# Two-layer encoder with attention, recurrence and retention branches over 544 tokens

A Trainium2 kernel in Tile, and a series of changes to it. Each change is traced through the code, then its result is given.

The kernel runs two encoder layers over 512 prompt columns and 32 sample columns, with features on the partitions. Weight chunks come in on the `Q` queue, `S` and `V` split them into high and low parts, and `block` sums three matmuls per weight block and column span in PSUM. Attention, gated recurrence, retention and normalisation are generators that `tick` advances by a clock, so their instructions are interleaved in the code at distances set mostly by `PACE`. Tiles come from tagged pools with a fixed number of slots, such as two for `sc`, one each for `pv` and `tp`, and 13 for `tmp`. The framework derives waits from the reads and writes of these tiles and returns a slot when all reads and writes of its tile are done.

## The inputs

The reference program's inputs, by name, type and shape:

~~~text
x_prompt: float32 [1, 512, 1024]
x_sample: float32 [1, 32, 1024]
p_prompt: float32 [2, 1, 512, 256]
p_sample: float32 [2, 1, 32, 256]
cache_k_a: float32 [2, 1, 256, 8, 64]
cache_v_a: float32 [2, 1, 256, 8, 64]
state_ret: float32 [2, 1, 8, 64, 64]
state_conv: float32 [2, 1, 3, 512]
state_lru: float32 [2, 1, 512]
w_in: float32 [2, 1024, 8192]
rel_table: float32 [2, 8, 257]
gn_gain: float32 [2, 512]
conv_w: float32 [2, 4, 512]
conv_b: float32 [2, 512]
w_gate_a: float32 [2, 8, 64, 64]
b_gate_a: float32 [2, 512]
w_gate_x: float32 [2, 8, 64, 64]
b_gate_x: float32 [2, 512]
lru_lambda: float32 [2, 512]
w_branch: float32 [2, 3, 512, 1024]
w_out: float32 [2, 1024, 1024]
ln_gain: float32 [2, 1024]
ln_bias: float32 [2, 1024]
w_ple: float32 [2, 256, 1024]
w_ple_gate: float32 [2, 1024, 1024]
~~~

## The kernel

This version passes the check below. Parts that the changes do not touch are left out, as marked.

~~~python
from contextlib import ExitStack
import numpy as np
import concourse.bass as bass
import concourse.tile as tile
from concourse import mybir
from concourse._compat import with_exitstack
F32 = mybir.dt.float32
F32R = mybir.dt.float32r
AF = mybir.ActivationFunctionType
ALU = mybir.AluOpType
MUL, ADD, SUB = ALU.mult, ALU.add, ALU.subtract
L = 2
D = 1024
NP, NS = 512, 32
N = NP + NS
H2 = N // 2
SPANS = ((0, 288), (288, N))
MM0 = 512 - SPANS[0][1]
TILES = ((0, 128), (128, 256), (256, 288), (288, 416), (416, N))
TILES_OF = ((0, 1, 2), (3, 4))
PAST = 256
HB = 64
ALPHA = float((2 * L) ** 0.25)
EPS = 1e-5
NEG = -1e30
BRANCH = {"A": 0, "B": 1, "C": 2}
COL0 = {"qa": 0, "ka": 512, "va": 1024, "za": 1536, "qb": 2048, "kb": 2560, "vb": 3072, "zb": 3584,
        "xr": 4096, "zc": 4608, "gA": 5120, "gB": 6144, "gC": 7168}
def layer_units():
    u = [[("pl", f)] for f in range(8)]
    u += [[("xr", 0), ("xr", 1)], [("wg", 0)], [("xr", 2)], [("xr", 3)]]
    u += [[("va", t)] for t in range(4)]
    for t in range(4):
        u += [[("qa", t)], [("ka", t)]]
# ... lines 35 to 39 left out
    u += [[(k, f)] for k in ("wo", "pg") for f in range(8)]
    return u
def blocks_of(kind):
    return 2 if kind == "pl" else 4 if kind[0] == "b" else 8
UNITS = layer_units()
BLOCKS = [(kind, t, k) for g in UNITS for k in range(blocks_of(g[0][0])) for kind, t in g]
NB = len(BLOCKS)
NCH = NB // 8
AT = {k: BLOCKS.index((k, 0, 0)) for k in ("xr", "wg", "pg")}
LEAD = 8
HELD = (6, 2)
WARM = 16
PACE = {
    "turn": 2, "tk": 1, "bc0": 3, "bc1": 4, "x": 5,
    "va0": 5, "va": 3, "step": 8, "attn_end": 17, "at1": 3, "at2": 2, "at3": 3, "sample": 11, "sa1": 4, "sa2": 4,
    "sa3": 3, "lt0": 2, "lt00": 8, "lt1": 8, "lt2": 5, "lt3": 3, "lru0": 3, "lru1": 3, "lru2": 1, "lru3": 3,
    "rope1": 6, "rope2": 5, "rope3": 3, "tok": 2, "kv": 4, "mu": 2, "mu2": 2, "dec": 2, "rs": 2, "y1": 3,
    "y2": 1, "y3": 1, "gn": 8, "gn1": 2, "gn2": 6, "gn3": 2}
VEC = {"va": 0, "tok": 0, "p0": 0, "p1": 0, "pt": 0, "kv": 0, "pv": 1, "yb": 0}
C_ID, C_O64, C_O1K, C_MK = 0, 128, 256, 384
C_COS, C_SIN = 512, 512 + N
C_XQ = C_SIN + N
C_XK = C_XQ + 4 * 128
C_G128, C_G32 = C_XK + 4 * 128, C_XK + 4 * 128 + 4
NC_ = C_G32 + 4
P_CW, P_CB, P_BA, P_BX, P_LAM, P_GN, P_LG, P_LB = 0, 16, 20, 24, 28, 32, 36, 44
P_SC, P_SL = 52, 64
P_S0 = 68
NPAR = P_S0 + 256
def constants():
# ... lines 70 to 77 left out
    c[:, C_COS:C_COS + N] = np.tile(np.cos(ang), (4, 1))
# ... lines 79 to 82 left out
    for h in range(8):
        rows = slice(64 * (h % 2), 64 * (h % 2) + 64)
        p = h // 2
        c[rows, C_XQ + p * 128:C_XQ + (p + 1) * 128] = np.exp(lg[h] * (i + 1.0))[None]
        c[rows, C_XK + p * 128:C_XK + (p + 1) * 128] = np.exp(-lg[h] * (i + 1.0))[None]
        c[rows, C_G128 + p] = np.exp(lg[h] * 128.0)
        c[rows, C_G32 + p] = np.exp(lg[h] * 32.0)
    return c
def bc(ap, dims):
    return bass.AP(ap.tensor, ap.offset, [ap.ap[0], *dims])
@with_exitstack
def encoder(ctx: ExitStack, tc, xT, pT, W, RB, KC, VC, PAR, CST, LGB, o_y, o_k, o_v, o_rp, o_rs, o_cv, o_lr):
    nc = tc.nc
    V, S, G, T, Q = nc.vector, nc.scalar, nc.gpsimd, nc.tensor, nc.sync
    pool = lambda name, bufs, **k: ctx.enter_context(tc.tile_pool(name=name, bufs=bufs, **k))
    cp = pool("cp", 1)
    slab = pool("slab", 15)
    wr = pool("wr", 4)
    wp = pool("wp", LEAD // 2 + 3)
    tp_ = pool("tmp", 13)
    sm = pool("sm", 6)
    qs = pool("qs", 1)
    PS = bass.MemoryType.PSUM
    ps_mm = pool("ps_mm", 2, space=PS)
    ps_sc = pool("ps_sc", 2, space=PS)
    ps_tp = pool("ps_tp", 1, space=PS)
    ps_pv = pool("ps_pv", 1, space=PS)
    def sl(name, dt=F32, shape=(128, 4, N)):
        return slab.tile(list(shape), dt, tag="slab", name=name)
    def tmp(name, shape=(128, N)):
        return tp_.tile(list(shape), F32, tag="tmp", name=name)
    def psum(kind):
        if kind == "mm":
            return ps_mm.tile([128, 1024], F32, tag="mm", name="mm")
        return {"sc": ps_sc, "tp": ps_tp, "pv": ps_pv}[kind].tile([128, 512], F32, tag=kind, name=kind)
    cst = cp.tile([128, NC_], F32, name="cst")
    par = [cp.tile([128, NPAR], F32, name=f"par{l}") for l in range(L)]
    eps = cp.tile([128, 1], F32, name="eps")
    sp = cp.tile([128, 2, L, 4], F32, name="sp")
    zero = cp.tile([128, H2], F32R, name="zero")
    mhalf = cp.tile([128, 3], F32, name="mhalf")
    bst = cp.tile([128, L, 5, 3, 6], F32, name="bst")
    lnst = cp.tile([128, L, 2, 15], F32, name="lnst")
    warm = cp.tile([128, 1], F32, name="warm")
    o64 = cp.tile([128, 128], F32R, name="o64")
# ... lines 128 to 130 left out
    def add(job, delay=1):
        jobs.append([job, clock[0] + delay])
    def tick():
        clock[0] += 1
        stream()
        for j in list(jobs):
            while j[1] <= clock[0]:
                d = next(j[0], None)
                if d is None:
                    jobs.remove(j)
                    break
                j[1] = clock[0] + d
    def need(env, key):
        while key not in env:
            assert jobs, key
            tick()
    raw, parts, held = {}, {}, {}
    at = {"load": 0, "split": 0, "use": 0, "more": 0}
    def load(pieces=1, between=lambda: None):
        c = at["load"]
        while c in held:
            c += 1
        if c < L * NCH:
            t = wr.tile([128, 8, 128], F32, tag="raw", name="raw")
            raw[c] = t
            for k in range(0, 8, 8 // pieces):
                Q.dma_start(out=t[:, k:k + 8 // pieces, :], in_=W[c // NCH, c % NCH, :, k:k + 8 // pieces, :])
                if k == 0:
                    between()
            at["load"] = c + 1
    def split(n, h, lo):
        t = raw[n // 8][:, n % 8:n % 8 + 2]
        S.copy(h, t)
        V.tensor_tensor(lo, t, h.bitcast(F32), SUB)
        parts[n // 2] = (h, lo)
    def hold(n):
        held[n // 8] = sl("held", F32R, (128, 2, 8, 128))
        return [[held[n // 8][:, i, k:k + 2] for i in range(2)] for k in range(0, 8, 2)]
    def stream(lead=LEAD):
        while at["split"] < L * NB and at["split"] <= at["use"] + at["more"] + lead:
            n = at["split"]
            kind, f, k = BLOCKS[n % NB]
            if n // 2 not in parts:
                if kind == "wg" or kind == "pg" and f >= HELD[n // NB]:
                    if n % 8 == 0:
                        at["hold"] = hold(n)
                    h, lo = at["hold"][n % 8 // 2]
                else:
                    h = wp.tile([128, 2, 128], F32R, tag="wh", name="wh")
                    lo = wp.tile([128, 2, 128], F32R, tag="wl", name="wl")
                split(n, h, lo)
                if n % 8 == 6:
                    load()
            at["split"] += 2
    def split_ahead(l):
        for c in range((l + 1) * NCH, (l + 1) * NCH + (AT["xr"] + 16) // 8):
            t = wr.tile([128, 8, 128], F32, tag="raw", name="raw")
            raw[c] = t
            Q.dma_start(out=t, in_=W[c // NCH, c % NCH])
            views = hold(8 * c)
            yield 8
            for i, v in enumerate(views):
                split(8 * c + 2 * i, *v)
                yield 3
    def block(ps, xh, xl, first, last, hfs=(0, 1), n=None):
        if n is None:
            n = at["use"]
            at["use"] += 1
        h, lo = parts[n // 2]
        for i, (w, x) in enumerate(((h, xh), (h, xl), (lo, xh))):
            for hf in hfs:
                a, b = SPANS[hf]
                T.matmul(ps[:, MM0 + a:MM0 + b], lhsT=w[:, n % 2, :], rhs=x[:, a:b],
                         start=first and i == 0, stop=last and i == 2)
    def copy(what, c=0):
        v = VEC[what]
        return V.tensor_copy if v == 1 or v == 2 and c % 2 else S.copy
    def hilo(h, lo, src):
        S.copy(h, src)
        V.tensor_tensor(lo, src, h.bitcast(F32), SUB)
    def busy(n):
        ps = psum("mm")
        for _ in range(n):
            T.matmul(ps[:, :H2], lhsT=zero[:, :128], rhs=zero, start=True, stop=True)
# ... lines 215 to 217 left out
    def ple_load(l):
        pr = sl("pr")
        ple_in[l] = (pr, sl("phl", F32R))
        for k in range(2):
            Q.dma_start(out=pr[:, k], in_=pT[l, :, k])
    def ple_split(l):
        pr, p2 = ple_in[l]
        for k in range(2):
            hilo(p2[:, k], p2[:, 2 + k], pr[:, k])
    V.memset(zero.bitcast(F32), 0.0)
    busy(WARM)
    V.memset(eps, EPS)
    V.memset(mhalf, -0.5)
    V.memset(lnst, 0.0)
    S.copy(warm, eps)
    load(2, lambda: ple_load(0))
    for k in range(0, 8, 2):
        if k < 6:
            load()
        Q.dma_start(out=x0[k // 4][:, k % 4:k % 4 + 2], in_=xT[:, k:k + 2])
    for l in range(L):
        Q.dma_start(out=par[l], in_=PAR[l])
    def decay_rates():
        t = tmp("rates", (128, 5, L, 4))
        lam, ng, e, z, acc = (t[:, i] for i in range(5))
        for l in range(L):
            V.tensor_copy(lam[:, l], par[l][:, P_LAM:P_LAM + 4])
# ... lines 245 to 256 left out
    def layer(l, env, nxt):
        pa = par[l]
        def pcol(c, t):
            return pa[:, c + t:c + t + 1]
        def flip(dst, src, c0, rows, eng):
            tp = psum("tp")
            for t in range(4):
                T.transpose(tp[:rows, t * 128:(t + 1) * 128], src[:, t, c0:c0 + rows], ident)
            eng(dst, tp[:rows])
        def tok_steps(src, tok, toks, d):
            for c in range(5):
                flip(tok[:, c] if c < 4 else toks, src, c * 128, 128 if c < 4 else NS, copy("va" if src is env["VA"] else "tok", c))
                yield d
        def bias_loads(p):
            for j in range(2):
                b = tmp("bias", (128, 512))
                Q.dma_start(out=b, in_=RB[l, 2 * p + j])
                env["bias", p, j] = b
        def va_job():
            tok, toks = sl("vatok", shape=(128, 4, 512)), tmp("vatoks", (NS, 512))
            yield from tok_steps(env["VA"], tok, toks, PACE["va"])
            env["vatok"], env["vatoks"] = tok, toks
        def exps(x, sc, b):
            s = sm.tile([128, 4], F32, tag="sst", name="sst")
            V.tensor_tensor_reduce(out=x, in0=sc, in1=b, scale=-1.0, scalar=3e38, op0=ADD, op1=ALU.min,
                                   accum_out=s[:, 0:1])
            S.activation(x, x, AF.Exp, bias=s[:, 0:1], scale=-1.0, accum_out=s[:, 1:2])
            return x, s
        def norm(x, s):
            V.reciprocal(s[:, 2:3], s[:, 1:2])
            V.tensor_scalar(x, x, s[:, 2:3], None, MUL)
        def attn_job():
            while not all(k in env for k in ("vatok", "gates", ("K", 0))):
                yield 2
            env["ya"] = sl("ya")
            bias_loads(0)
            yield 4
            for p in range(4):
                while ("K", p) not in env:
                    yield 2
                for j in range(2):
                    G.memset(env["bias", p, j][0:64, 448:512], NEG)
                for qs in ((0, 1), (2,), (3,)):
                    if qs[0] == 2 and p < 3:
                        bias_loads(p + 1)
                    add(attn_step(p, qs))
                    yield PACE["step"]
            yield PACE["attn_end"]
            env["ya1"] = True
        def attn_step(p, qs):
            QTh, QTl, KTh, KTl = (env[k] for k in ("QTh", "QTl", "KTh", "KTl"))
            scs, xs, todo = [psum("sc") for _ in range(2)], [], []
            o = 0
            now = [], []
            for j in range(2):
                xs.append(tmp("sx", (128, 512)))
            for i in qs:
                n = (i + 1) * 128
                for k, (q_, k_) in enumerate(((QTh, KTh), (QTl, KTh), (QTh, KTl))):
                    for j in range(2):
                        r = slice(64 * j, 64 * j + 64)
                        T.matmul(scs[j][:, o:o + n], lhsT=q_[r, p, i * 128:i * 128 + 128], rhs=k_[r, p, :n],
                                 start=k == 0, stop=k == 2)
                for j in range(2):
                    now[j].append((xs[j][:, o:o + n], scs[j][:, o:o + n], env["bias", p, j][:, 512 - n:]))
                o += n
            for j in range(2):
                for a in todo:
                    norm(*a)
                todo = [exps(*a) for a in now[j]]
                yield PACE["at1"]
            for a in todo:
                norm(*a)
            yield PACE["at2"]
            for j in range(2):
                tp = psum("tp")
                for c in range(0, o, 128):
                    T.transpose(tp[:, c:c + 128], xs[j][:, c:c + 128], ident)
                copy("p%d" % j)(xs[j][:, :o], tp[:, :o])
                yield PACE["at3"]
            if qs[0] == 0:
                env["pv"] = psum("pv")
            pv = env["pv"]
            o = 0
            for i in qs:
                for kt in range(i + 1):
                    for j in range(2):
                        h = 2 * p + j
                        T.matmul(pv[64 * j:64 * j + 64, i * 128:i * 128 + 128],
                                 lhsT=env["vatok"][:, kt, h * 64:h * 64 + 64], rhs=xs[j][:, o:o + 128],
                                 start=kt == 0, stop=kt == i)
                    o += 128
            if qs[-1] == 3:
                copy("pv")(env["ya"][:, p, :NP], pv)
        def sample_loads():
            t = sl("kvc", shape=(128, 4 * N))
            ks = t[:, :4 * (PAST + NS)].rearrange("p (a b) -> p a b", a=4)
            vc = t[:, 4 * (PAST + NS):].rearrange("p (a b) -> p a b", a=2)
            Q.dma_start(out=ks[:, :, :PAST], in_=KC[l])
            Q.dma_start(out=vc, in_=VC[l])
            V.tensor_copy(ks[:, :, PAST:], env["kn"])
            return ks, vc
        def sample_job():
            ks, vc = sample_loads()
            sb = [tmp("sb", (128, PAST + NS)) for _ in range(2)]
            for h in range(8):
                Q.dma_start(out=sb[h % 2][32 * (h // 2):32 * (h // 2) + 32],
                            in_=RB[l, h, 0:NS, 128:128 + PAST + NS])
            while "ya" not in env:
                yield 2
            yield PACE["sample"]
            xs = []
            for j in range(2):
                r = slice(64 * j, 64 * j + 64)
                sc = psum("sc")
                for p in range(4):
                    T.matmul(sc[32 * p:32 * p + 32, :PAST + NS], lhsT=env["qs"][r, p], rhs=ks[r, p],
                             tile_position=(64 * j, 32 * p))
                xs.append(exps(tmp("sx", (128, PAST + NS)), sc[:, :PAST + NS], sb[j]))
                yield PACE["sa1"]
            for x in xs:
                norm(*x)
            yield PACE["sa2"]
            pts = []
            for j in range(2):
                x = xs[j][0]
                tp = psum("tp")
                for kt in range(3):
                    rows = 128 if kt < 2 else NS
                    T.transpose(tp[:rows, kt * 128:(kt + 1) * 128], x[:, kt * 128:kt * 128 + rows], ident)
                x = tmp("PT", (128, 384))
                copy("pt")(x[:, :256], tp[:, :256])
                copy("pt")(x[:NS, 256:], tp[:NS, 256:384])
                pts.append(x)
                yield PACE["sa3"]
            pv = psum("sc")
            for p in range(4):
                for kt in range(3):
                    rows = 128 if kt < 2 else NS
                    for j in range(2):
                        h = 2 * p + j
                        hs = slice(h * 64, h * 64 + 64)
                        T.matmul(pv[64 * j:64 * j + 64, p * 32:p * 32 + 32],
                                 lhsT=vc[:, kt, hs] if kt < 2 else env["vatoks"][:, hs],
                                 rhs=pts[j][:rows, kt * 128 + p * 32:kt * 128 + p * 32 + 32],
                                 start=kt == 0, stop=kt == 2, tile_position=(0, 64 * j))
            V.tensor_copy(env["ya"][:, :, NP:], pv[:, :128].rearrange("p (a b) -> p a b", a=4))
            env["ya2"] = True
        W547 = NP + 3 + NS
        def lru_tile(t):
            if t == 0:
                env["lru"] = [sl("lru_r"), sl("lru_i"), sl("lru_a")]
            R, I, _ = env["lru"]
            xrp = env["xrp"]
            xc = tmp("xc", (128, W547))
            S.activation(xc, xrp[:, t, 0:W547], AF.Identity, scale=pcol(P_CW, t), bias=pcol(P_CB, t))
            for j in range(1, 4):
                V.scalar_tensor_tensor(xc, xrp[:, t, j:j + W547], pcol(P_CW + 4 * j, t), xc, MUL, ADD)
            yield PACE["lt1"]
            xch, xcl = (tp_.tile([128, W547], F32R, tag="tmp", name="xch") for _ in range(2))
            hilo(xch, xcl, xc)
            yield PACE["lt2"]
            for g in range(2):
                w, lo = ([parts[(l * NB + AT["wg"] + g * 4 + t) // 2][i][:, t % 2] for i in range(2)])
                ps = psum("sc"), psum("pv")
                for i, (wg, x) in enumerate(((w, xch), (w, xcl), (lo, xch))):
                    for p_, c0 in ((ps[0], 0), (ps[1], W547 - 274)):
                        T.matmul(p_[:, :274], lhsT=wg, rhs=x[:, c0:c0 + 274], start=i == 0, stop=i == 2)
                d = (I if g else R)[:, t]
                b_ = pcol(P_BX if g else P_BA, t)
                S.activation(d[:, :274], ps[0][:, :274], AF.Sigmoid, bias=b_)
                S.activation(d[:, 274:NP], ps[1][:, 1:NP - 273], AF.Sigmoid, bias=b_)
                S.activation(d[:, NP:], ps[1][:, 274 - NS:274], AF.Sigmoid, bias=b_)
# ... lines 430 to 435 left out
        def lru_job():
            R, I, A = env["lru"]
# ... lines 438 to 460 left out
        def rope_tile(key, t, x):
            a = env[key][:, t]
            sw = tmp("swap")
            for b in range(0, 128, 64):
                Q.dma_start(out=sw[b:b + 32], in_=a[b + 32:b + 64])
# ... lines 466 to 477 left out
        def ret_job():
            e3 = lambda ap: ap.rearrange("p (h e) -> p h e", e=64)
            while ("KB", 3) not in env or "ya1" not in env or "ya2" not in env:
                yield 2
            KB = env["KB"]
            vt, vts = sl("vbtok", shape=(128, 4, 512)), tmp("vbtoks", (NS, 512))
            yield from tok_steps(env["VB"], vt, vts, PACE["tok"])
            kt, kts = sl("kbtok", shape=(128, 4, 512)), tmp("kbtoks", (NS, 512))
            yield from tok_steps(KB, kt, kts, PACE["tok"])
            kv = sl("kv", shape=(128, 16, 64))
            std = sl("states", shape=(128, 16, 128))
            G.memset(std, 0.0)
            kvs = tmp("kvs", (128, 4, 64))
            for c in range(5):
                ps = psum("sc")
                for p in range(4):
                    for j in range(2):
                        hs = slice((2 * p + j) * 64, (2 * p + j) * 64 + 64)
                        T.matmul(ps[64 * j:64 * j + 64, p * 64:p * 64 + 64],
                                 lhsT=kt[:, c, hs] if c < 4 else kts[:, hs],
                                 rhs=vt[:, c, hs] if c < 4 else vts[:, hs], tile_position=(0, 64 * j))
                copy("kv")(kv[:, 4 * c:4 * c + 4] if c < 4 else kvs, ps[:, :256].rearrange("p (a b) -> p a b", a=4))
                yield PACE["kv"]
            mu = sm.tile([128, 64], F32, tag="mu", name="mu", bufs=1)
            vh = vt.rearrange("p c (h e) -> p (c h) e", e=64)
            for c in range(4):
                V.tensor_reduce(mu[:, 8 * c:8 * c + 8], vh[:, 8 * c:8 * c + 8], mybir.AxisListType.X, ADD)
                yield PACE["mu"]
            V.tensor_reduce(mu[:NS, 32:40], e3(vts), mybir.AxisListType.X, ADD)
            V.tensor_scalar(mu[:, :32], mu[:, :32], 1.0 / 64, None, MUL)
            V.tensor_scalar(mu[:NS, 32:40], mu[:NS, 32:40], 1.0 / 64, None, MUL)
            for c in range(4):
                e = vh[:, 8 * c:8 * c + 8]
                G.tensor_tensor(e, e, bc(mu[:, 8 * c:8 * c + 8], [[1, 8], [0, 64]]), SUB)
                yield PACE["mu2"]
            G.tensor_tensor(e3(vts), e3(vts), bc(mu[:NS, 32:40], [[1, 8], [0, 64]]), SUB)
            yield 2
            g128 = bc(cst[:, C_G128:C_G128 + 4], [[1, 4], [0, 64]])
            s0 = e3(pa[:, P_S0:P_S0 + 256])
            for c in range(4):
                e = kv[:, 4 * c:4 * c + 4]
                if c:
                    V.tensor_tensor(e, e, kv[:, 4 * c - 4:4 * c], ADD)
                V.tensor_tensor(e, e, g128, MUL)
                yield PACE["dec"]
            V.tensor_tensor(kvs, kvs, s0, ADD)
            V.tensor_tensor(kvs, kvs, bc(cst[:, C_G32:C_G32 + 4], [[1, 4], [0, 64]]), MUL)
            yield 3
            Q.dma_start(out=o_rp[l], in_=kv[:, 12:16])
            Q.dma_start(out=o_rs[l], in_=kvs)
            smu = mu[:, 40:56]
            V.tensor_reduce(smu[:, :12], kv[:, :12], mybir.AxisListType.X, ADD)
            V.tensor_reduce(smu[:, 12:], s0, mybir.AxisListType.X, ADD)
            V.tensor_scalar(smu, smu, 1.0 / 64, None, MUL)
            yield 3
            for j in range(2):
                r = slice(64 * j, 64 * j + 64)
                V.tensor_tensor(std[r, :12, 64 * j:64 * j + 64], kv[r, :12], bc(smu[r, :12], [[1, 12], [0, 64]]), SUB)
                V.tensor_tensor(std[r, 12:, 64 * j:64 * j + 64], s0[r], bc(smu[r, 12:], [[1, 4], [0, 64]]), SUB)
            yield 6
            while ("QB", 3) not in env or "ya1" not in env:
                yield 2
            QB = env["QB"]
            mask = cst[:, C_MK:C_MK + 128]
            ins = tmp("ins", (NS, 2, 4, 32))
            for j in range(2):
                r = slice(64 * j, 64 * j + 64)
                sc = psum("sc")
                for p in range(4):
                    T.matmul(sc[:NS, p * 32:p * 32 + 32], lhsT=KB[r, p, NP:], rhs=QB[r, p, NP:],
                             tile_position=(64 * j, 0))
                V.tensor_tensor(ins[:, j], sc[:NS, :128].rearrange("p (a b) -> p a b", a=4),
                                bc(mask[:NS, :NS], [[0, 4], [1, 32]]), MUL)
            yield 2
            for p in range(4):
                inn, scs = [], [psum("sc") for _ in range(2)]
                for c in range(4):
                    cc = slice(c * 128, c * 128 + 128)
                    for j in range(2):
                        r = slice(64 * j, 64 * j + 64)
                        T.matmul(scs[j][:, cc], lhsT=KB[r, p, cc], rhs=QB[r, p, cc])
                for sc in scs:
                    x = tmp("inner", (128, 512))
                    V.tensor_tensor(x.rearrange("p (c i) -> p c i", c=4), sc.rearrange("p (c i) -> p c i", c=4),
                                    bc(mask, [[0, 4], [1, 128]]), MUL)
                    inn.append(x)
                    yield PACE["y1"]
                yield PACE["y2"]
                pv = psum("pv")
                for c in range(4):
                    cc = slice(c * 128, c * 128 + 128)
                    for j in range(2):
                        h = 2 * p + j
                        T.matmul(pv[64 * j:64 * j + 64, cc], lhsT=vt[:, c, h * 64:h * 64 + 64], rhs=inn[j][:, cc],
                                 start=c == 0, stop=False)
                for c in range(1, 4):
                    cc = slice(c * 128, c * 128 + 128)
                    T.matmul(pv[:, cc], lhsT=std[:, (c - 1) * 4 + p], rhs=QB[:, p, cc], start=False, stop=c == 3)
                copy("yb")(QB[:, p, :NP], pv)
                yield PACE["y3"]
            pv = psum("pv")
            for q in range(4):
                for j in range(2):
                    h = 2 * q + j
                    T.matmul(pv[64 * j:64 * j + 64, q * 32:q * 32 + 32], lhsT=vts[:, h * 64:h * 64 + 64],
                             rhs=ins[:, j, q], start=q == 0, stop=False, tile_position=(0, 64 * j))
            for q in range(4):
                T.matmul(pv[:, q * 32:q * 32 + 32], lhsT=std[:, 12 + q], rhs=QB[:, q, NP:], start=False, stop=q == 3)
            S.copy(QB[:, :, NP:], pv[:, :128].rearrange("p (a b) -> p a b", a=4))
            yield 2
            env["yb_"] = QB
            for t in range(4):
                add(group_norm(t), 1 + PACE["gn"] * t)
        def group_norm(t):
            y = env["yb_"][:, t]
            sq = tmp("sq")
            S.activation(sq, y, AF.Square)
            yield PACE["gn1"]
            h, lo = (tp_.tile([128, N], F32R, tag="tmp", name="sqh") for _ in range(2))
            hilo(h, lo, sq)
            yield PACE["gn2"]
            ps = psum("sc"), psum("sc")
            for hf in range(2):
                for i, x in enumerate((h, lo)):
                    T.matmul(ps[hf][:, :H2], lhsT=o64, rhs=x[:, hf * H2:(hf + 1) * H2], start=i == 0, stop=i == 1)
            for hf in range(2):
# ... lines 604 to 613 left out
        def span(hf):
            return slice(0, N) if hf is None else slice(*SPANS[hf])
        last = l == L - 1
        def rt(f, hf):
            return env["r", f // 4][:, f % 4, span(hf)]
        bs = bst[:, l]
        def turn(ps, c, f0, f1):
            a, b = TILES[c]
            for f in range(f0, f1):
                T.transpose(ps[:b - a, f % 4 * 128:f % 4 * 128 + 128], env["r", f // 4][:, f % 4, a:b], ident)
        def stats(ps, c, i, f0, f1):
            n = TILES[c][1] - TILES[c][0]
            V.bn_stats(bs[:n, c, i], ps[:n, f0 % 4 * 128:(f1 - 1) % 4 * 128 + 128])
        def stats_job(hf, q):
            for c in range(5) if hf is None else TILES_OF[hf]:
                n = TILES[c][1] - TILES[c][0]
                ps = psum("sc")
                turn(ps, c, 4 * q, 4 * q + 4)
                stats(ps, c, q, 4 * q, 4 * q + 4)
                if last:
                    env["tk", c, q] = tmp("tk", (128, 512))
                    S.copy(env["tk", c, q][:n], ps[:n])
                yield PACE["tk"]
            if q:
                add(ln_job(hf), 0)
        def stats_end(t):
            for c in TILES_OF[1]:
                if t == 6:
                    env["tk", c, 1] = psum("tp" if c == 3 else "pv")
                ps = env["tk", c, 1]
                turn(ps, c, *((4, 7) if t == 6 else (7, 8)))
                stats(ps, c, 1 + t % 6, *((4, 7) if t == 6 else (7, 8)))
                yield 0
            if t == 7:
                add(ln_job(1), 0)
        def ln_job(hf):
            tiles = TILES_OF[hf]
            end = last and hf
            np_ = len(tiles)
            w = lnst[:, l, hf]
            mv, e, A, B = w[:, :2 * np_].rearrange("p (a b) -> p a b", b=2), w[:, 6:6 + np_], w[:, 9:9 + np_], w[:, 12:12 + np_]
# ... lines 655 to 658 left out
            G.tensor_tensor(A, e, mhalf[:, :np_], ALU.pow)
            if last:
                yield from tok_ln(hf, tiles, mv, A, B)
                return
            V.scalar_tensor_tensor(B, mv[:, :, 0], -1.0, A, MUL, MUL)
            yield PACE[f"bc{hf}"]
            AB = []
            first = SPANS[hf][0]
            for q, src in enumerate((B, A)):
                ps = psum("sc" if hf else "tp" if q else "pv")
                for i, c in enumerate(tiles):
                    a, b = TILES[c]
                    T.matmul(ps[:, a - first:b - first], lhsT=bc(src[:b - a, i:i + 1], [[0, 128]]),
                             rhs=ident[:b - a, :b - a])
                AB.append(ps[:, :SPANS[hf][1] - first])
            A = tmp("lnA")[:, span(hf)]
            V.tensor_copy(A, AB[1])
            yield 1
            while hf and ("x", 7, 0) not in nxt:
                yield 1
            for f in range(2, 8):
                G.tensor_tensor(rt(f, hf), rt(f, hf), A, MUL)
            for f in range(9):
                if f < 8:
                    r, y = rt(f, hf), tmp("lnY")[:, span(hf)]
                    S.activation(y, AB[0], AF.Identity, scale=pcol(P_LG, f), bias=pcol(P_LB, f))
                    if f < 2:
                        V.tensor_tensor(r, r, A, MUL)
                    V.scalar_tensor_tensor(r, r, pcol(P_LG, f), y, MUL, ADD)
                if f:
                    e = f - 1
                    h, lo = (st[k][e // 4][:, e % 4, span(hf)] for k in ("xh", "xl"))
                    hilo(h, lo, rt(e, hf))
                    nxt["x", e, hf] = True
                yield 1 + f % 2
        def tok_ln(hf, tiles, mv, A, B):
            work = [(q, i, c) for q in range(2) for i, c in enumerate(tiles)]
            gain, bias = (env["gb"][:, k * 1024:k * 1024 + 1024].rearrange("p (a b) -> p a b", a=2) for k in range(2))
            xs = {}
            for q, i, c in work:
                n = TILES[c][1] - TILES[c][0]
                x = env["tk", c, q][:n]
                y = xs[q, i] = tmp("ty", (128, 512))[:n] if hf and q else x
                V.scalar_tensor_tensor(y, x, mv[:n, i, 0:1], gain[:n, q], SUB, MUL)
                if not hf:
                    yield 1
            for q, i, c in work:
# ... lines 706 to 712 left out
        KEY = {"ka": "KT", "va": "VA", "qb": "QB", "kb": "KB", "vb": "VB"}
        def evac(kind, t, ps, hf=None):
# ... lines 715 to 742 left out
            elif kind == "qa":
                if t == 0:
                    env["QTh"], env["QTl"] = sl("QTh", F32R), sl("QTl", F32R)
                    env["qs"], env["kn"] = (qs.tile([128, 4, NS], F32, name=k) for k in ("qs", "kn"))
# ... lines 747 to 814 left out
        def gate(t, ps, hf):
            r = rt(t, hf)
            sg = tmp("sg")[:, span(hf)]
            S.activation(sg, ps[:, MM0:MM0 + N][:, span(hf)], AF.Sigmoid)
            yield 1
            V.tensor_tensor(sg, sg, env["ple", t // 4][:, t % 4, span(hf)], MUL)
            V.tensor_tensor(r, r, sg, ADD)
            if t == 3 or t == 7 and not (last and hf):
                yield PACE["turn"]
                add(stats_job(hf, t // 4), 0)
            elif t in (6, 7) and last and hf:
                add(stats_end(t), 2 * (t == 6))
# ... lines 827 to 889 left out
    def x_job(env):
        for k in range(8):
            a, b = k // 4, k % 4
            hilo(st["xh"][a][:, b], st["xl"][a][:, b], x0[a][:, b])
            env["x", k, 0] = env["x", k, 1] = True
            yield 2
        Q.dma_start(out=cst, in_=CST)
        yield 2
        yield from decay_rates()
        S.copy(o64, cst[:, C_O64:C_O64 + 128])
# ... lines 900 to 908 left out
def kernel(**inputs):
# ... lines 910 to 913 left out
    def feat(a, t):
        a = np.moveaxis(a, -1, 0)
        return np.moveaxis(a.reshape(t, 128, *a.shape[1:]), 0, 1)
    xT = feat(np.concatenate([g["x_prompt"][0], g["x_sample"][0]]), 8)
    pT = np.stack([feat(np.concatenate([g["p_prompt"][l, 0], g["p_sample"][l, 0]]), 2) for l in range(L)])
    W = np.empty((L, NCH, 128, 8, 128), f32)
# ... lines 920 to 935 left out
    RB = np.ascontiguousarray(g["rel_table"][:, :, idx])
    KC = np.stack([feat(g["cache_k_a"][l, 0].reshape(PAST, 512), 4) for l in range(L)])
    VC = np.stack([g["cache_v_a"][l, 0].reshape(2, 128, 512).transpose(1, 0, 2) for l in range(L)])
    PAR = np.empty((L, 128, NPAR), f32)
# ... lines 940 to 955 left out
    for k in ins:
        ins[k] = np.ascontiguousarray(ins[k])
        args.append(nc.dram_tensor(f"in_{k}", ins[k].shape, F32, kind="ExternalInput").ap())
    for k, shape in outs.items():
        args.append(nc.dram_tensor(k, shape, F32, kind="ExternalOutput").ap())
# ... lines 961 to 963 left out
    def tok(a):
        return a.transpose(2, 1, 0).reshape(a.shape[2], -1)
    def both(a, n):
        return [np.stack([tok(a[l][:, :, s]).reshape(1, -1, *n) for l in range(L)])
                for s in (slice(0, a.shape[3] * NP // N), slice(a.shape[3] * NP // N, None))]
# ... lines 969 to 976 left out
~~~

## The check

Each version is built for the chip and then run in the instruction-level simulator with its race detector on. The run must end, and the outputs must be finite and agree with the reference within bounds. A version can fail by a data race (a PSUM bank conflict among them), a semaphore race, a deadlock, NaN or inf, wrong values, a read of memory that it has not written, or a refusal by the build. The simulator fills memory that was never written with NaN and refuses most reads of bytes that still belong to an earlier tile. Tile gives a tile its slot at its first write; tiles of one tag take their slots in the order in which the code first writes them, while other ready work may be reordered; a deadlock over slots is found when the kernel is built.

## Change 1, to the kernel above

~~~diff
--- before.py
+++ after.py
@@ -665,7 +665,7 @@
             AB = []
             first = SPANS[hf][0]
             for q, src in enumerate((B, A)):
-                ps = psum("sc" if hf else "tp" if q else "pv")
+                ps = psum("sc")
                 for i, c in enumerate(tiles):
                     a, b = TILES[c]
                     T.matmul(ps[:, a - first:b - first], lhsT=bc(src[:b - a, i:i + 1], [[0, 128]]),
~~~

In `ln_job`, the change takes both broadcast tiles collected in `AB` from the PSUM tag `sc` in either half, where the first half used `pv` and `tp`. Two things are to be checked: whether the two `sc` slots serve `AB` and the `sc` tiles of jobs interleaved with `ln_job` without a circular wait, and whether `AB[0]` keeps its bytes until the last `S.activation` reads it.

The tag `sc` has 2 slots. In each half, `AB[1]` is read once, by `V.tensor_copy(A, AB[1])`, while `AB[0]` is read by `S.activation(y, AB[0], ...)` up to f = 7, at least eleven ticks after the broadcast. In the lines shown, the second half waits for the first only at `while hf and ("x", 7, 0) not in nxt`. That line stands below its own broadcasts and its copy into `lnA`, so it can write these while the first half is still looping, the case that the wait is there for.

The two slots then hold both halves' `AB[0]`, and the matmul into the second half's `AB[1]` needs the first half's slot. That slot returns after the first half's remaining activations. Each first writes an `lnY` of tag `tmp`, later in the code than the second half's `lnA`, also `tmp`, so `lnA` must be written before them. Its first write is `V.tensor_copy(A, AB[1])`, which reads the tile that has no slot. The circle is closed.

At the second place, a tile keeps its slot through its last reader, so `AB[0]` is not overwritten before that. That same hold stops the build.

Verdict: it deadlocks.

Result: the version deadlocked.

~~~text
DeadlockException: Deadlock detected!
Tile raw_8492 (needed by I-8493, InstDMACopy from kernel.py::157) is waiting for a slot of tag 'raw' (without tag= or offset=, a tile's tag is its name) of pool 'wr' (bufs=4); all of that tag's slots are held by raw_7882, raw_7971, raw_8053, raw_8099.
Tile sc_8367 (needed by I-8368, InstMatmult from kernel.py::671) is waiting for a slot of tag 'sc' (without tag= or offset=, a tile's tag is its name) of pool 'ps_sc' (bufs=2); all of that tag's slots are held by sc_8244, sc_8364.
If the tiles on a line above must be live at the same time, raise bufs= for their tag or give some of them another tag.
  line 961, in kernel: with tile.TileContext(nc) as tc:
~~~

## Change 2, to the kernel above

~~~diff
--- before.py
+++ after.py
@@ -549,13 +549,18 @@
                 V.tensor_tensor(ins[:, j], sc[:NS, :128].rearrange("p (a b) -> p a b", a=4),
                                 bc(mask[:NS, :NS], [[0, 4], [1, 32]]), MUL)
             yield 2
-            for p in range(4):
-                inn, scs = [], [psum("sc") for _ in range(2)]
+            def scores(p):
+                scs = [psum("sc") for _ in range(2)]
                 for c in range(4):
                     cc = slice(c * 128, c * 128 + 128)
                     for j in range(2):
                         r = slice(64 * j, 64 * j + 64)
                         T.matmul(scs[j][:, cc], lhsT=KB[r, p, cc], rhs=QB[r, p, cc])
+                return scs
+            yield 4
+            scs = scores(0)
+            for p in range(4):
+                inn = []
                 for sc in scs:
                     x = tmp("inner", (128, 512))
                     V.tensor_tensor(x.rearrange("p (c i) -> p c i", c=4), sc.rearrange("p (c i) -> p c i", c=4),
~~~

The change moves the score matmuls of `ret_job` into a function `scores(p)`, adds `yield 4`, and calls `scores(0)` ahead of the loop over `p`. Two things are to be checked: whether the two `sc` tiles stay allocated to `scs` through their last read, and whether `scs` holds the scores of pair `p` in every pass that builds `inn`.

`scs` is a list of two `sc` tiles, written once by the eight matmuls of `scores(0)`. They are read by `V.tensor_tensor(x.rearrange(...), sc.rearrange(...), ...)` under `for sc in scs`, in each of the four passes over `p`. A slot returns only when every reader of its tile is done, so both tiles stay allocated until pass 3 has read them. Inside the loop `ret_job` asks for no other `sc` tile. The first place holds.

At the second place, `scores(p)` uses `KB[r, p, cc]` and `QB[r, p, cc]`, and the only call is `scores(0)`, above the loop. Nothing in the loop assigns `scs` again. Pass 0 builds `inn` from pair 0, as it should; passes 1, 2 and 3 build `inn` from pair 0 as well.

Those passes multiply the values of heads 2 to 7, `vt[:, c, h * 64:h * 64 + 64]`, by the scores of heads 0 and 1, and store the sum in `QB[:, p, :NP]`. Three of the four pairs are wrong in all 512 prompt columns. The sample columns use `ins`, which has its own matmuls per pair, and stay right.

Verdict: it gives wrong values.

Result: the version gave wrong values.

~~~text
output 0 (1, 512, 1024): relative error 4.664e-01 (under 2e-2 is asked for); farthest at (0, 85, 597): -1.8262939453125 for 1.7008765935897827
output 1 (1, 32, 1024): relative error 1.873e-06 (under 2e-2 is asked for); farthest at (0, 22, 673): 0.2110445499420166 for 0.21105819940567017
output 2 (2, 1, 512, 8, 64): relative error 2.255e-01 (under 2e-2 is asked for); farthest at (1, 0, 101, 2, 37): -1.432359218597412 for 1.2838953733444214
output 3 (2, 1, 512, 8, 64): relative error 2.247e-01 (under 2e-2 is asked for); farthest at (1, 0, 70, 6, 3): -1.640548586845398 for 0.5757346153259277
output 4 (2, 1, 32, 8, 64): relative error 9.343e-07 (under 2e-2 is asked for); farthest at (1, 0, 2, 2, 43): 0.6822670698165894 for 0.6822601556777954
[cut]
~~~

## Change 3, to the kernel above

~~~diff
--- before.py
+++ after.py
@@ -51,7 +51,7 @@
 WARM = 16
 PACE = {
     "turn": 2, "tk": 1, "bc0": 3, "bc1": 4, "x": 5,
-    "va0": 5, "va": 3, "step": 8, "attn_end": 17, "at1": 3, "at2": 2, "at3": 3, "sample": 11, "sa1": 4, "sa2": 4,
+    "va0": 5, "va": 3, "step": 8, "attn_end": 9, "at1": 3, "at2": 2, "at3": 3, "sample": 11, "sa1": 4, "sa2": 4,
     "sa3": 3, "lt0": 2, "lt00": 8, "lt1": 8, "lt2": 5, "lt3": 3, "lru0": 3, "lru1": 3, "lru2": 1, "lru3": 3,
     "rope1": 6, "rope2": 5, "rope3": 3, "tok": 2, "kv": 4, "mu": 2, "mu2": 2, "dec": 2, "rs": 2, "y1": 3,
     "y2": 1, "y3": 1, "gn": 8, "gn1": 2, "gn2": 6, "gn3": 2}
@@ -289,6 +289,7 @@
             while not all(k in env for k in ("vatok", "gates", ("K", 0))):
                 yield 2
             env["ya"] = sl("ya")
+            env["pvs"] = []
             bias_loads(0)
             yield 4
             for p in range(4):
@@ -302,9 +303,14 @@
                     add(attn_step(p, qs))
                     yield PACE["step"]
             yield PACE["attn_end"]
+            flush()
             env["ya1"] = True
+        def flush():
+            while env["pvs"]:
+                env["pvs"].pop(0)()
         def attn_step(p, qs):
             QTh, QTl, KTh, KTl = (env[k] for k in ("QTh", "QTl", "KTh", "KTl"))
+            flush()
             scs, xs, todo = [psum("sc") for _ in range(2)], [], []
             o = 0
             now = [], []
@@ -334,6 +340,8 @@
                     T.transpose(tp[:, c:c + 128], xs[j][:, c:c + 128], ident)
                 copy("p%d" % j)(xs[j][:, :o], tp[:, :o])
                 yield PACE["at3"]
+            env["pvs"].append(lambda: attn_pv(p, qs, xs))
+        def attn_pv(p, qs, xs):
             if qs[0] == 0:
                 env["pv"] = psum("pv")
             pv = env["pv"]
@@ -549,13 +557,17 @@
                 V.tensor_tensor(ins[:, j], sc[:NS, :128].rearrange("p (a b) -> p a b", a=4),
                                 bc(mask[:NS, :NS], [[0, 4], [1, 32]]), MUL)
             yield 2
-            for p in range(4):
-                inn, scs = [], [psum("sc") for _ in range(2)]
+            def scores(p):
+                scs = [psum("sc") for _ in range(2)]
                 for c in range(4):
                     cc = slice(c * 128, c * 128 + 128)
                     for j in range(2):
                         r = slice(64 * j, 64 * j + 64)
                         T.matmul(scs[j][:, cc], lhsT=KB[r, p, cc], rhs=QB[r, p, cc])
+                return scs
+            scs = scores(0)
+            for p in range(4):
+                inn = []
                 for sc in scs:
                     x = tmp("inner", (128, 512))
                     V.tensor_tensor(x.rearrange("p (c i) -> p c i", c=4), sc.rearrange("p (c i) -> p c i", c=4),
@@ -564,15 +576,17 @@
                     yield PACE["y1"]
                 yield PACE["y2"]
                 pv = psum("pv")
+                for c in range(1, 4):
+                    cc = slice(c * 128, c * 128 + 128)
+                    T.matmul(pv[:, cc], lhsT=std[:, (c - 1) * 4 + p], rhs=QB[:, p, cc], start=c == 1, stop=False)
                 for c in range(4):
                     cc = slice(c * 128, c * 128 + 128)
                     for j in range(2):
                         h = 2 * p + j
                         T.matmul(pv[64 * j:64 * j + 64, cc], lhsT=vt[:, c, h * 64:h * 64 + 64], rhs=inn[j][:, cc],
-                                 start=c == 0, stop=False)
-                for c in range(1, 4):
-                    cc = slice(c * 128, c * 128 + 128)
-                    T.matmul(pv[:, cc], lhsT=std[:, (c - 1) * 4 + p], rhs=QB[:, p, cc], start=False, stop=c == 3)
+                                 start=False, stop=c == 3)
+                if p < 3:
+                    scs = scores(p + 1)
                 copy("yb")(QB[:, p, :NP], pv)
                 yield PACE["y3"]
             pv = psum("pv")
~~~

The change defers the attention value matmuls through `env["pvs"]`, shortens `attn_end` to 9, issues `scores(p + 1)` early, and puts the `std` matmuls first in `pv`. Two things are to be checked: whether the last `attn_step` has appended its `attn_pv` before the final `flush()` in `attn_job`, and whether the first 128 columns of `pv` start afresh without a `start` of their own.

Let the last `attn_step` be added at tick 0. `add` starts it at tick 1, and its yields are 3, 3, 2, 3 and 3, so it appends its `attn_pv` at tick 15. `attn_job` yields `PACE["step"]`, 8, and then `PACE["attn_end"]`, 9, so its `flush()` comes at tick 17. The step before was added at tick -8 and appended at tick 7. The list then holds the steps `(2,)` and `(3,)` of pair 3, and `pop(0)` runs them in that order. The copy into `env["ya"][:, p, :NP]` is thus written above `env["ya1"] = True`. The first place holds with two ticks over.

In `ret_job`, `pv` is one bank of 512 fp32 columns. Its first matmul, `std` for `c == 1`, has the only true `start` and covers 128 partitions. The Trainium skill, "PSUM — Partial Sum Buffer", states that this clears the written-bits of the whole bank in all quadrants written, not just of its own columns.

Columns 0 to 127 therefore have clear bits when the two value matmuls of chunk 0 arrive, one per 64 partitions, and they overwrite. Chunks 1 to 3 add onto their state term.

Verdict: it passes the check.

Result: the version passed the check.
